# A change to a kernel

A Trainium2 kernel in raw Bass. Each change is traced through the code before it is run; then its result is given, and at the end why.

## The inputs

From the reference program:

~~~python
D_MODEL = 1024
BATCH = 1
SEQ = 512
DEPTH = 4
CHUNK = 64
N_META = 16
N_MIXERS = 3
N_POOL_LAYERS = (DEPTH + 2) // 3
N_DIFF_LAYERS = (DEPTH + 1) // 3
N_CONV_LAYERS = DEPTH // 3
POOL_WINDOWS = (2, 4, 8, 16)
POOL_GROUP = D_MODEL // len(POOL_WINDOWS)
DA_HEADS = 8
DA_HEAD_DIM = D_MODEL // (2 * DA_HEADS)
Q_BLOCK = 128
REL_BUCKETS = 32
REL_MAX_DIST = 128
CONV_WIDTH = 31
FFN_HIDDEN = ((8 * D_MODEL + 3 * 256 - 1) // (3 * 256)) * 256
RMS_EPS = 1e-6
LN_EPS = 1e-5
SUBLN_EPS = 1e-5
kernel_name = 'hybrid_pool_diffattn_conformer_trunk'
_drawn_inputs = setup_inputs
def setup_inputs(seed: int = 0) -> dict:
    key = jax.random.key(seed)
    ks = jax.random.split(key, 32)
    D, F = D_MODEL, FFN_HIDDEN
    return {
        'x': _normal(ks[0], (BATCH, SEQ, D), 1.0),
        'meta_tokens': _normal(ks[1], (N_META, D), 1.0),
        'norm_mix_g': 1.0 + _normal(ks[2], (DEPTH, D), 0.05),
        'norm_ffn_g': 1.0 + _normal(ks[3], (DEPTH, D), 0.05),
        'final_norm_g': 1.0 + _normal(ks[4], (D,), 0.05),
        'rel_bias_table': _normal(ks[5], (REL_BUCKETS, DA_HEADS), 0.5),
        'pool_w': _normal(ks[6], (N_POOL_LAYERS, len(POOL_WINDOWS), POOL_GROUP, POOL_GROUP), POOL_GROUP ** -0.5),
        'pool_b': _normal(ks[7], (N_POOL_LAYERS, D), 0.02),
        'pool_scale': 0.5 + _normal(ks[8], (N_POOL_LAYERS, D), 0.05),
        'attn_w_qkv': _normal(ks[9], (N_DIFF_LAYERS, D, 3 * D), D ** -0.5),
        'attn_w_o': _normal(ks[10], (N_DIFF_LAYERS, D, D), D ** -0.5),
        'attn_lambda_q1': _normal(ks[11], (N_DIFF_LAYERS, DA_HEAD_DIM), 0.1),
        'attn_lambda_k1': _normal(ks[12], (N_DIFF_LAYERS, DA_HEAD_DIM), 0.1),
        'attn_lambda_q2': _normal(ks[13], (N_DIFF_LAYERS, DA_HEAD_DIM), 0.1),
        'attn_lambda_k2': _normal(ks[14], (N_DIFF_LAYERS, DA_HEAD_DIM), 0.1),
        'attn_subln_g': 1.0 + _normal(ks[15], (N_DIFF_LAYERS, 2 * DA_HEAD_DIM), 0.05),
        'conv_w_in': _normal(ks[16], (N_CONV_LAYERS, D, 2 * D), D ** -0.5),
        'conv_b_in': _normal(ks[17], (N_CONV_LAYERS, 2 * D), 0.02),
        'conv_dw_w': _normal(ks[18], (N_CONV_LAYERS, CONV_WIDTH, D), CONV_WIDTH ** -0.5),
        'conv_dw_b': _normal(ks[19], (N_CONV_LAYERS, D), 0.02),
        'conv_ln_g': 1.0 + _normal(ks[20], (N_CONV_LAYERS, D), 0.05),
        'conv_ln_b': _normal(ks[21], (N_CONV_LAYERS, D), 0.02),
        'conv_w_out': _normal(ks[22], (N_CONV_LAYERS, D, D), D ** -0.5),
        'conv_b_out': _normal(ks[23], (N_CONV_LAYERS, D), 0.02),
        'ffn_w_gate': _normal(ks[24], (DEPTH, D, F), D ** -0.5),
        'ffn_w_up': _normal(ks[25], (DEPTH, D, F), D ** -0.5),
        'ffn_w_down': _normal(ks[26], (DEPTH, F, D), F ** -0.5),
    }
def setup_inputs(seed=0):
    import zlib
    import numpy as np
    out = dict(_drawn_inputs(seed))
    spreads = {}
    factors = {'conv_b_in': 6.062, 'conv_dw_b': 3.624, 'conv_ln_b': 6.416, 'conv_b_out': 4.35}
    for name, (base, spread) in spreads.items():
        noise = np.random.default_rng([zlib.crc32(name.encode()), seed]).standard_normal(out[name].shape)
        drawn = base * np.exp(spread * noise) if base else spread * noise
        out[name] = __import__('jax').numpy.asarray(drawn.astype(out[name].dtype))
    for name, factor in factors.items():
        out[name] = (out[name] * factor).astype(out[name].dtype)
    return out
~~~

## The kernel

This version passes the check below. Parts that the changes do not touch are left out, as marked.

~~~python
import itertools
import math
from contextlib import ExitStack
import numpy as np
import concourse.bass as bass
from concourse import mybir
F32 = mybir.dt.float32
F32R = mybir.dt.float32r
I32 = mybir.dt.int32
ALU = mybir.AluOpType
ACT = mybir.ActivationFunctionType
ds = bass.ds
P = 128
D = 1024
SEQ = 512
META = 16
TOK = META + SEQ
HALF = TOK // 2
# ... lines 19 to 21 left out
HEADS = 8
# ... lines 23 to 46 left out
QT = SEQ // P
RMS_EPS, LN_EPS, SUBLN_EPS = 1e-6, 1e-5, 1e-5
LAM_INIT = 0.8 - 0.6 * math.exp(-0.3 * 1)
SLOT = 1024
# ... lines 51 to 82 left out
ROWS = 50
# ... lines 84 to 108 left out
    cols, first = [], {}
    def phase(name, sizes):
        first[name] = len(cols)
# ... lines 112 to 139 left out
class Memory:
    def __init__(self, nc, ctx):
# ... lines 142 to 152 left out
        self.ident = new("ident", [P, P])
# ... lines 154 to 156 left out
        self.rstd = new("rstd", [P, TOK])
        self.sumsq = new("sumsq", [P, TOK])
        self.square = new("square", [P, TOK])
# ... lines 160 to 166 left out
        self.rms_eps = self.lam_s[:, 6:7]
# ... lines 168 to 207 left out
        self.bias = new("bias", [P, HEADS * TOK])
# ... lines 209 to 223 left out
        self.om_work = new("om_work", [P, P])
# ... lines 225 to 247 left out
        self.o_r = new("o_r", [P, 5])
# ... lines 249 to 253 left out
        self.o_diag_lo = self.w_lo[:, 2:4, EARLY * P:SLOT]
# ... lines 255 to 279 left out
        self.out_rows = new("out_rows", [P, QT, D])
        self.gain_rows = new("gain_rows", [P, D])
        self.out_squares = new("out_squares", [P, D])
class Semaphores:
    def __init__(self, sem):
# ... lines 285 to 301 left out
        self.lo_ready = sem("lo_ready")
        self.negated = sem("negated")
        self.cv_added = sem("cv_added")
        self.lo_added = [sem(f"lo_added{n}") for n in range(2)]
# ... lines 306 to 308 left out
        self.token_sums = sem("token_sums")
        self.diag_ready = sem("diag_ready")
        self.rstd_sums = sem("rstd_sums")
        self.rstd_ready = sem("rstd_ready")
        self.rooted = sem("rooted")
# ... lines 314 to 343 left out
        self.turned_hi = sem("turned_hi")
        self.turned_lo = sem("turned_lo")
        self.pv_done = sem("pv_done")
        self.o_copied = sem("o_copied")
        self.o_squares = sem("o_squares")
# ... lines 349 to 354 stand in the diff
        self.o_normed = sem("o_normed")
        self.o_hi_ready = sem("o_hi_ready")
        self.o_lo_ready = sem("o_lo_ready")
        self.qk_meta_copied = sem("qk_meta_copied")
        self.v_meta_copied = sem("v_meta_copied")
# ... lines 360 to 424 left out
def group_of(h):
    return GROUPS.get(h) if isinstance(h, int) else None
# ... lines 427 to 440 left out
def trunk(nc, a, out):
    cols, first = plan()
    tiles = len(cols)
    ctx = ExitStack()
    with ctx:
# ... lines 446 to 457 left out
        def halves(ap, half=HALF):
            return ap if half == SEQ else ap.rearrange("p (b n) -> p b n", b=2)
        def banks(b, half):
            return ps[:, b, 0:SEQ] if half == SEQ else ps[:, b:b + 2, 0:half]
# ... lines 462 to 484 left out
        def _(sp):
# ... lines 486 to 505 left out
            def free(off, i, per):
                if off >= SLOTS:
                    sp.wait_ge(s.lo_ready, off + i * per - SLOTS + 1)
# ... lines 509 to 529 left out
            def load_ffn(layer):
                wg, wu, wd = (a[name][layer] for name in ("ffn_w_gate", "ffn_w_up", "ffn_w_down"))
                part0, down0 = first[f"part{layer}"], first[f"down{layer}"]
                def load_product_pair(i, q):
                    f0 = HEAD_F + 2 * q
                    for slot, (w, f) in enumerate(((wg, f0 + 1), (wg, f0), (wu, f0 + 1), (wu, f0))):
                        if q in (0, 2 * MID_PARTS):
                            sp.wait_ge(s.lo_ready, i * 4 + (part0 + 2 * q + slot + 1))
# ... lines 538 to 603 left out
        def _(pool):
# ... lines 605 to 610 left out
            pool.affine_select(out=m.ident[:, :], in_=m.ident[:, :], compare_op=ALU.not_equal, fill=1.0, base=0,
# ... lines 612 to 633 left out
            diagonal = m.ident[:, :].rearrange("p (o c) -> p o c", o=1).to_broadcast([P, 4, P])
# ... lines 635 to 638 left out
            def sum_squares(r, hn):
                wait(pool, s.token_sums, r)
                wait(pool, s.rstd_ready, r)
# ... lines 642 to 647 left out
                with pool.Fori(0, NB) as d:
                    if r in SUMS_OF_SQUARES:
                        pool.wait_ge(s.square_ready, d + (squares_before(r) + 1))
                        square = blk({R_FFN1: m.o_square, R_FFN2: m.cv_square}.get(r, m.x_square), d)
                    else:
                        pool.wait_ge(s.h_ready, d + (NB * hn + 1))
                        pool.tensor_tensor(m.square[:, :], blk(m.h, d), blk(m.h, d), ALU.mult)
                        pool.drain()
                        square = m.square[:, :]
                    pool.tensor_tensor(m.sumsq[:, :], m.sumsq[:, :], square, ALU.add).then_inc(s.sumsq_ready, 1)
# ... lines 658 to 660 left out
            for i0, n, b in bucket_runs():
                last = pool.tensor_copy(m.rel[:, i0:i0 + n], m.table[:, b:b + 1].to_broadcast([HEADS, n]))
# ... lines 663 to 667 left out
            pool.dma_start(m.bias[:, :].rearrange("p (h n) -> p h n", h=HEADS),
# ... lines 669 to 672 left out
            pool.memset(m.om_work[:, :], 0.0)
# ... lines 674 to 676 left out
            for hd in range(HEADS):
                at = slice(hd * META, (hd + 1) * META)
                pool.dma_start(m.bias_meta[at, at],
                               bass.AP(rel_dram.tensor, hd * P * REL_PITCH - REL0, [[REL_PITCH - 1, META], [1, META]]))\
                    .then_inc(s.bias_in, 16)
            pool.wait_ge(s.bias_in, 16 * (1 + HEADS))
            for hd in range(HEADS):
                pool.memset(m.bias[0:CHUNK, hd * TOK + BIAS0 + CHUNK:(hd + 1) * TOK], MASKED)
            pool.drain()
            pool.tensor_copy(m.bias_cur[:, :], m.bias[:, 0:TOK]).then_inc(s.bias_cur_ready, 1)
            def row_factors(hd):
                x, r, t, v = m.o_x[:, :], m.o_r[:, :], m.o_t[:, :], m.o_v[:, :]
                pool.wait_ge(s.o_guessed, hd + 1)
                for step in range(2):
# ... lines 691 to 698 left out
                        pool.drain()
                        pool.tensor_scalar(t, t, 1.0, 1.875, ALU.mult, ALU.add)
                    else:
                        pool.tensor_scalar(t, t, -0.5, 1.5, ALU.mult, ALU.add)
# ... lines 703 to 710 stand in the diff
                    e.then_inc(s.o_diagonal, 1)
                    return
                pool.tensor_copy(m.o_r_hi[:, :], m.o_r[:, :])
# ... lines 714 to 719 stand in the diff
                row_factors(hd - 1)
            with pool.Fori(1, HEADS - 2) as hd:
                next_head(hd)
            for hd in (HEADS - 2, HEADS - 1):
                next_head(hd)
# ... lines 725 to 727 left out
                pool.wait_ge(s.cv_ready, c + 1)
                if c > 0:
                    pool.wait_ge(s.cv_added, 16 * c)
                pool.dma_start(m.cv_sum[:, :], blk(m.cv, c), accum_op=ALU.add).then_inc(s.cv_added, 16)
# ... lines 732 to 745 stand in the diff
                if c > 1:
                    add_channels(c - 2)
            add_channels(NB - 2)
            sum_squares(R_FFN2, H_CONV)
# ... lines 750 to 760 left out
        def _(pe):
# ... lines 762 to 779 left out
            def sum_squares(square):
                for j, d in enumerate(LN_SUMS):
# ... lines 782 to 785 left out
                    for n, t in enumerate((0, 128, 256, 384, TOK - P)):
                        at = j * 5 + n
                        mm = pe.matmul(ps[:, 7, at:at + P], blk(square, d, t, P), m.ones[:, :], start=True, stop=True)
# ... lines 789 to 795 left out
            def spread_rstd(r):
                pe.wait_ge(s.diag_ready, spreads(r) + 1)
                for hf in range(2):
                    mm = pe.matmul(ps[:, 6 + hf, 0:HALF], m.ones[:, :], m.square[:, hf * HALF:(hf + 1) * HALF],
                                   start=True, stop=True)
                mm.then_inc(s.rstd_sums, 1)
            def pool_layer(name, which, r, yn, hn):
                t0 = first[name]
                def rows_times_weights(i, groups=range(4)):
                    base = 2 * (i % 4)
                    rows = TILE_ROWS[i]
                    if i == 3 and r not in SUMS_OF_ROWS:
                        pe.wait_ge(s.rstd_ready, r + 1)
                    if i == 4:
                        pe.wait_ge(s.z_ready, TILES * which + 1)
                    for g in groups:
                        if i == 0:
                            pe.wait_ge(s.lo_ready, t0 + g + 1)
# ... lines 814 to 881 left out
            def pair_layer(name, n, e0, r, yn, hn, t0, half, conv=False, pooled=None):
                tile0 = first[name]
                def head_by_blocks():
# ... lines 885 to 899 left out
                    pe.wait_ge(s.lo_ready, tile0 + 2)
# ... lines 901 to 912 left out
                def pairs(i, head, pars=range(2)):
                    for par in pars:
# ... lines 915 to 921 left out
                        for c in range(2):
# ... lines 923 to 925 left out
                            if head and par == 1 and c == 1:
                                pe.wait_ge(s.rstd_ready, r + 1)
                            pe.wait_ge(s.lo_ready, i * 4 + (t + 1))
# ... lines 929 to 949 left out
            def out_layer(name, hn, x_hi, x_lo, split, per_round, ready, ready0, entry, t0=0, half=HALF):
                tile0 = first[name]
                per = per_round * len(split)
                def round_of(i, head):
                    for g in range(per_round):
# ... lines 955 to 960 left out
                        for c, n in enumerate(split):
                            t = tile0 + g * len(split) + c
                            pe.wait_ge(s.lo_ready, i * per + (t + 1))
# ... lines 964 to 973 left out
            def conv_out():
# ... lines 975 to 980 left out
                for g in range(4):
                    pe.wait_ge(s.lo_ready, tile0 + g + 1)
# ... lines 983 to 987 left out
                for g in range(NB):
                    if g >= 4:
                        pe.wait_ge(s.lo_ready, tile0 + g + 1)
# ... lines 991 to 993 left out
            def ffn(layer, r, yn, hn, t0=0, half=HALF, pooled=None):
# ... lines 995 to 1034 left out
                def part(i, j):
# ... lines 1036 to 1043 left out
                    for d in range(4):
                        if d % 2 == 0:
                            pe.wait_ge(s.lo_ready, i * 4 + (t + d // 2 + 1))
# ... lines 1047 to 1062 left out
                    for d in range(4, NB):
                        if d % 2 == 0:
                            pe.wait_ge(s.lo_ready, i * 4 + (t + d // 2 + 1))
                            pe.wait_ge(s.part_read, i * 4 + (parts0 + 4 * j + d // 2 - 1))
                        block_of(d, 0, 4)
                def down():
# ... lines 1069 to 1076 left out
                    for d in range(2):
                        pe.wait_ge((s.snaps, s.c11_ready)[d], 2 * done)
                        pe.wait_ge(s.lo_ready, down0 + d + 1)
# ... lines 1080 to 1084 left out
                    for d in range(2, NB):
                        pe.wait_ge(s.lo_ready, down0 + d + 1)
# ... lines 1087 to 1089 left out
                def down_rows():
# ... lines 1091 to 1093 left out
                    def rows_of(i, b, k0, k1):
# ... lines 1095 to 1101 left out
                        for k in range(k0, k1):
                            pe.wait_ge(s.lo_ready, down0 + k + 1)
# ... lines 1104 to 1138 left out
            def project(h, par, c, k0, k1):
                head = isinstance(h, int) and h == 0
                tile0 = first["attn"]
                if k0 == 0:
                    if head and c == 0:
# ... lines 1144 to 1146 left out
                    elif not head:
# ... lines 1148 to 1150 left out
                for k in range(k0, k1):
                    t = tile0 + (c if c < 2 else 2 + k // 4)
                    kk = k if c < 2 else k % 4
                    if kk == 0:
                        pe.wait_ge(s.lo_ready, h * 4 + (t + 1))
                    if head and c == 0:
# ... lines 1157 to 1184 left out
            def first_scores(h, par):
                score(h, par, 0)
                score(h, par, 1)
                if group_of(h):
                    score_meta(h)
            def turn_weights(h, tiles_j):
                for n, j in enumerate(tiles_j):
                    w = (m.weights0, m.weights1)[j % 2]
                    pe.wait_ge(s.weights_ready, tile_number(h, j) + 1)
                    for i in range(j + 1):
                        col = (i * len(tiles_j) + n) * P
                        pe.transpose(ps[:, 7, col:col + P], w[:, META + i * P:META + (i + 1) * P], m.ident[:, :])
                    mm = pe.transpose(ps[:, 6, n * P:(n + 1) * P], w[:, 0:P], m.ident[:, :])
                return mm
            def weights_times_v(h):
# ... lines 1200 to 1206 left out
                if group_of(h):
# ... lines 1208 to 1211 left out
            def o_sums(h):
# ... lines 1213 to 1216 left out
                if group_of(h):
                    mm = pe.matmul(ps[:, 6, QT:QT + 1], m.om_work[:, :], m.ones[:, 0:1], start=True, stop=True)
                mm.then_inc(s.turned, 1)
            def spread_factors(h):
# ... lines 1221 to 1224 left out
                            pe.wait_ge(s.o_diag_rest, 1)
                        mm = pe.matmul(ps[:, 7, j0 * P:j1 * P], m.ones[:, :], m.o_diag[:, j0 * P:j1 * P], start=True, stop=True)
                else:
                    for n, diagonal in enumerate((m.o_diag_hi, m.o_diag_lo)):
# ... lines 1229 to 1234 stand in the diff
                for i in range(QT):
                    pe.transpose(ps[:, 7, i * P:(i + 1) * P], m.v[:, META + i * P:META + (i + 1) * P], m.ident[:, :])
                mm = pe.transpose(ps[:, 6, 0:P], m.v[:, 0:P], m.ident[:, :])
                if group_of(h):
                    pe.wait_ge(s.v_meta_copied, h + 1)
                    mm = pe.transpose(ps[:, 6, P:2 * P], m.v_meta[:, :], m.ident[:, :])
# ... lines 1241 to 1243 left out
            def out_early(g, k):
                tile = first["attn_out"] + g
                if k == 0:
                    pe.wait_ge(s.lo_ready, tile + 1)
# ... lines 1248 to 1269 left out
            def out_late(g):
                tile = first["attn_out"] + NB + g // 2
                if g % 2 == 0:
                    pe.wait_ge(s.lo_ready, tile + 1)
# ... lines 1274 to 1288 left out
            def turn_last_weights(h):
                banks67_free(h + 2, "w3")
                mm = turn_weights(h, (3,))
                if group_of(h):
                    pe.wait_ge(s.weights_ready, tile_number(h, QT) + 1)
                    mm = pe.transpose(ps[:, 6, P:2 * P], m.weights_meta[:, :], m.ident[:, :])
                mm.then_inc(s.turned, 1)
            def attention_step(h, par, proj, mid, old):
                h1, h2 = h - 1, h - 2
# ... lines 1298 to 1301 left out
                if old:
                    turn_last_weights(h2)
# ... lines 1304 to 1311 left out
                if old:
                    pe.wait_ge(s.scores_read, tile_number(h1, QT if group_of(h1) else 1) + 1)
                    pe.wait_ge(s.turned_lo, turn_number(h, "w3") + 1)
                    weights_times_v(h2)
# ... lines 1316 to 1320 left out
                if old:
                    banks67_free(h, "sums")
                    o_sums(h2)
                if mid:
                    if old:
                        pe.wait_ge(s.o_copied, h2 + 1)
# ... lines 1327 to 1343 left out
            def attention_last_scores():
                h, h1, h2 = HEADS, HEADS - 1, HEADS - 2
# ... lines 1346 to 1359 left out
                pe.wait_ge(s.o_copied, h2 + 1)
# ... lines 1361 to 1373 left out
            def attention_end():
                h2 = HEADS - 1
                turn_last_weights(h2)
                some_early(3)
                pe.wait_ge(s.turned_lo, turn_number(HEADS + 1, "w3") + 1)
                weights_times_v(h2)
                some_early(3)
                banks67_free(HEADS + 1, "sums")
                o_sums(h2)
                some_early(5)
                banks67_free(HEADS + 1, "o")
                spread_factors(h2)
# ... lines 1386 to 1393 left out
            for i, n in enumerate(TILE_ROWS):
# ... lines 1395 to 1397 left out
                for d in range(NB):
                    mm = pe.transpose(ps[:, 2 * (i % 3) + d // 4, (d % 4) * P:(d % 4) * P + n],
                                      m.x_rows[0:n, i, d * P:(d + 1) * P], m.ident[0:n, 0:n])
# ... lines 1401 to 1403 left out
            for d in range(NB):
                mm = pe.transpose(ps[:, 7, d * ROWS:(d + 1) * ROWS], m.vec_rows[:, d * P:(d + 1) * P],
                                  m.ident[0:ROWS, 0:ROWS])
# ... lines 1407 to 1421 left out
            pair_layer("conv_in", NB, 2 * HEAD_F, R_CONV, Y_CONV, H_FFN1, 0, HALF, conv=True)
# ... lines 1423 to 1443 left out
        def ahead(name, n_groups, per_group, rounds):
            t0 = first[name]
            def tiles_of(last, g):
                shift = (rounds - 1) * (n_groups // rounds) * per_group if last else 0
# ... lines 1448 to 1452 left out
        def _(act):
# ... lines 1454 to 1460 left out
                act.activation(m.w_hi[:, slot, 0:n], m.w_raw[:, slot, 0:n], ACT.Copy).then_inc(s.hi_ready, 1)
            def y_hi(d, hn, yn, row, t0, n):
                act.wait_ge(s.h_ready, d + (NB * hn + 1))
                act.activation(blk(m.y_hi, d, t0, n), blk(m.h, d, t0, n), ACT.Copy, scale=vec_col(row, d))\
# ... lines 1465 to 1472 stand in the diff
                    act.activation(blk(square, d), blk(src, d), ACT.Square).then_inc(s.square_ready, 1)
            def negative_hi(t):
                act.activation(m.w_lo[:, t % SLOTS, :], m.w_raw[:, t % SLOTS, :], ACT.Copy, scale=-1.0)\
                   .then_inc(s.negated, 1)
# ... lines 1477 to 1492 stand in the diff
                one(n_rounds - 1, True)
            def pool_layer(name, which, r, y_in, hn, yn, row):
                tile0 = first[name]
                if name == "pool0":
# ... lines 1497 to 1506 left out
                def add_bias(d):
                    act.wait_ge(s.y_ready, NB * y_in + d + 1)
                    act.activation(blk(m.h, d), blk(m.h, d), ACT.Identity, bias=m.pool_bs[:, which, d:d + 1])\
# ... lines 1510 to 1514 left out
                for i in range(TILES):
# ... lines 1516 to 1520 left out
                    act.activation(m.z_hi[0:n, i, :].rearrange("p (b n) -> p b n", b=2), ps[0:n, base:base + 2, :],
                                   ACT.Copy, scale=m.tok_r[0:n, i:i + 1]).then_inc(s.z_hi_ready, 1)
# ... lines 1523 to 1648 left out
            def exponentials(h, j):
# ... lines 1650 to 1658 left out
                for c in range(2):
                    e = act.activation(scores[rows, c, 0:keys], scores[rows, c, 0:keys], ACT.Exp,
                                       bias=neg_max[rows, c:c + 1], accum_out=m.row_sum[rows, 5 * c + j:5 * c + j + 1])
                e.then_inc(s.exps_ready, 1)
            def weights_hi(h, what, j0, j1, group=None):
                act.wait_ge(s.turned, turn_number(h, what) + 1)
                n, last = j1 + 1 - j0, j1 + 1
# ... lines 1666 to 1715 left out
            def attention_step(h, proj, mid, old):
                h1, h2 = h - 1, h - 2
# ... lines 1718 to 1805 left out
            act.activation(m.lam_s[:, 2:4], m.lam_s[:, 0:2], ACT.Exp).then_inc(s.lam_exps, 1)
# ... lines 1807 to 1833 left out
            def clear_edges():
# ... lines 1835 to 1837 left out
                for t in (m.u_hi, m.u_lo):
                    act.activation(t[:, :, :, 0], m.ident[:, 0:4].rearrange("p (a b) -> p a b", a=2), ACT.Copy, scale=0.0)
                act.wait_ge(s.vec_lo_ready, 1)
            def conv_gate(c):
# ... lines 1842 to 1849 left out
                for tap in range(tensor_taps(c)):
                    for dst, w in ((m.tap_hi, m.vec_hi), (m.tap_lo, m.vec_lo)):
                        e = act.activation(dst[:, par, LAST_TAPS - tap, :], m.diag[:, :], ACT.Copy,
                                           scale=w[:, ds(c * ROWS + (ROW_DW + tap), 1)].bitcast(F32))
                e.then_inc(s.taps_ready, 1)
                act.wait_ge(s.pairs_read, c + (2 * HEAD_F + 1))
                act.activation(m.cv_sig[:, :], m.cv_gate[:, :], ACT.Sigmoid, bias=vec_col(ROW_CONV_IN + 1, c))\
# ... lines 1857 to 1866 left out
            act.wait_ge(s.tile_used, first["conv_in"])
            act.activation(m.vec_hi[:, :], m.vec[:, :], ACT.Copy).then_inc(s.vec_hi_ready, 1)
            rounds("conv_in", NB, 2, NB // 2, conv_gate, True, negate=True)
            act.wait_ge(s.conv_done, NB - 1)
            swap_odd(NB - 2, 0)
            for g in (2, 3):
                split_hi(first["conv_out"] + g, 0, 0, SLOT)
# ... lines 1874 to 1876 left out
            for c in range(NB):
                act.wait_ge(s.cv_scaled, c + 1)
                act.activation(blk(m.cv, c), blk(m.cv, c), ACT.Silu, scale=vec_col(ROW_LNG, c),
                               bias=vec_col(ROW_LNB, c)).then_inc(s.cv_silu_ready, 1)
# ... lines 1881 to 1885 left out
            rounds("conv_out", NB, 1, 2, conv_out, True, 2, {2: [(first["up2"] - 4 + c, SLOT) for c in range(2)], 3: []})
# ... lines 1887 to 1889 left out
            for i in range(QT):
# ... lines 1891 to 1896 left out
                act.activation(m.out_rows[:, i, 0:SEQ], m.out_rows[:, i, 0:SEQ], ACT.Copy, scale=m.tok_r[:, i:i + 1])\
                    .then_inc(s.first_ready, 1)
        @block.vector
        def _(dve):
            def split_lo(t, i, per, n):
                if n == 0:
                    return
                slot = t % SLOTS
                dve.wait_ge(s.hi_ready, i * per + (t + 1))
                dve.tensor_tensor(m.w_lo[:, slot, 0:n], m.w_raw[:, slot, 0:n],
                                  m.w_hi[:, slot, 0:n].bitcast(F32), ALU.subtract).then_inc(s.lo_ready, 1)
# ... lines 1908 to 1928 left out
                rsqrt_seed(x, r)
                rsqrt_steps(x, r, m.tok_t[:, 0:n])
            def add_squares(r, j, square):
                dve.wait_ge(s.square_ready, squares_before(r) + 2 * j + 2)
# ... lines 1933 to 1947 stand in the diff
                sums = m.tok_x[:, 0:n] if r in SUMS_OF_ROWS else ps[:, 7, 0:n]
                if r in SUMS_OF_PAIRS:
                    sums = m.tok_x[:, 0:n]
                    dve.tensor_reduce(out=sums, in_=ps[:, 7, 0:n * len(LN_SUMS)].rearrange("p (j n) -> p n j", n=n),
                                      axis=mybir.AxisListType.X, op=ALU.add)
                    dve.drain()
                e = dve.tensor_scalar(m.tok_x[:, 0:n], sums, 1.0 / D, eps, ALU.mult, ALU.add)
                if not spread:
                    e.then_inc(s.rstd_ready, 1)
# ... lines 1957 to 1960 left out
                for i in range(QT):
                    dve.tensor_scalar(m.square[:, i * P:(i + 1) * P], m.ident[:, :], m.tok_r[:, i:i + 1], None,
                                      ALU.mult)
                dve.tensor_scalar(m.square[:, QT * P:TOK], m.ident[:, P - META:P], m.tok_r[:, QT:QT + 1], None,
# ... lines 1965 to 1968 left out
                dve.tensor_copy(halves(m.rstd[:, :]), banks(6, HALF)).then_inc(s.rstd_ready, 1)
                dve.drain()
            def rounds(name, groups, per_group, n_rounds, epilogue, before=None, early=0, first_part=None, given=None,
                       split=True):
                tiles_of = ahead(name, groups, per_group, n_rounds)
                per_round = groups // n_rounds
                def one(i, last, head=False):
                    for g in range(per_round):
                        if first_part and early:
                            first_part(i * per_round + g)
                        for t, n in given[g] if last and given and g in given else tiles_of(last, g):
                            if split and not (last and g < early):
                                split_lo(t + (early if head else 0), i, per_round * per_group, n)
                        if first_part and not early:
                            first_part(i * per_round + g)
                        if head and g == 0 and before:
                            before()
                        epilogue(i * per_round + g)
                begin = 0
                if before or early:
                    one(0, False, True)
                    begin = 1
                if begin < n_rounds - 1:
                    with dve.Fori(begin, n_rounds - 1) as i:
                        one(i, False)
                one(n_rounds - 1, True)
            def pool_layer(name, which, r, yn, hn, row):
# ... lines 1996 to 2003 left out
                if name == "pool0":
                    for c in (0, 1):
                        split_lo(tile0 + c, 0, 0, cols[tile0 + c])
                    for d in range(NB):
                        y_lo(d, Y_POOL0, ROW_MIX + 0, 0, TOK)
                        if d in (1, 3):
                            split_lo(tile0 + (3 + d) // 2, 0, 0, cols[tile0 + (3 + d) // 2])
# ... lines 2011 to 2015 left out
                if name == "pool0":
                    dve.wait_ge(s.lam_in, 16 * 4)
                    for n in range(2):
                        dve.drain()
                        e = dve.tensor_tensor_reduce(out=m.lam_prod[:, :], in0=m.lam_rows[:, 2 * n, :],
                                                     in1=m.lam_rows[:, 2 * n + 1, :], scale=1.0, scalar=0.0, op0=ALU.mult,
# ... lines 2022 to 2031 left out
                split_lo(tile0 + 4, 0, 0, cols[tile0 + 4])
                add_windows(0)
                split_lo(tile0 + 5, 0, 0, cols[tile0 + 5])
# ... lines 2035 to 2040 left out
            def out_rounds(name, per_group, n_rounds, half, t0, bank_bias, yn, row, sets=(0, 4), early=0, given=None,
                           before_low=None):
                def add(d):
# ... lines 2044 to 2047 left out
                    hd = halves(blk(m.h, d, t0, SEQ if half == SEQ else 2 * half), half)
# ... lines 2049 to 2061 left out
            def ffn(layer, r, yn, row, t0=0, half=HALF):
# ... lines 2063 to 2182 left out
                def tile_lo(i, j, c):
                    dve.wait_ge(s.hi_ready, i * 4 + (part0 + 4 * j + c + 1))
                    dve.tensor_tensor(m.w_lo[:, c, :], m.w_raw[:, c, :], m.w_hi[:, c, :].bitcast(F32), ALU.subtract)\
                       .then_inc(s.lo_ready, 1)
                def add_part(i, j, c):
                    dve.wait_ge(s.tile_used, i * 4 + (part0 + 4 * j + c + 1))
                    hd = m.h[:, 2 * c * TOK:(2 * c + 2) * TOK].rearrange("p (d t) -> p d t", d=2)[:, :, t0:t0 + n]
                    if half == SEQ:
                        src = ps[:, 4 * (c % 2):4 * (c % 2) + 2, 0:SEQ]
                    else:
                        hd = hd.rearrange("p d (b n) -> p d b n", b=2)
                        src = ps[:, 4 * (c % 2):4 * (c % 2) + 4, 0:half].rearrange("p (d b) n -> p d b n", d=2)
                    dve.tensor_tensor(hd, src, hd, ALU.add).then_inc(s.part_read, 1)
# ... lines 2196 to 2229 left out
                if layer == 3:
                    for c in range(SLOTS, LAST_F):
                        at = slice((c - SLOTS) * SLOT, (c - SLOTS + 1) * SLOT)
                        dve.wait_ge(s.hi_ready, down0 + c + 1)
                        dve.tensor_tensor(m.y_lo[:, at], m.w_raw[:, (down0 + c) % SLOTS, :], m.y_hi[:, at].bitcast(F32),
                                          ALU.subtract).then_inc(s.lo_ready, 1)
# ... lines 2236 to 2243 left out
            def row_maxima(h, par, j):
# ... lines 2245 to 2247 left out
                dve.wait_ge(s.scores_done, tile_number(h, j if j > 1 else QT if group_of(h) else 1) + 1)
# ... lines 2249 to 2298 left out
            def weights_lo(h, what, j0, j1, group=None):
                dve.wait_ge(s.turned_hi, split_number(h, what) + 1)
                n, last = j1 + 1 - j0, j1 + 1
# ... lines 2302 to 2312 left out
                dve.tensor_tensor(m.wtm[STRIP:STRIP + META, j0:last, :],
                                  ps[0:META, 6, 0:(last - j0) * P].rearrange("p (j e) -> p j e", e=P),
                                  m.wtm[0:META, j0:last, :].bitcast(F32), ALU.subtract).then_inc(s.turned_lo, 1)
            def guess_factors(h, step):
                dve.wait_ge(s.turned, turn_number(step, "sums") + 1)
                n = QT + bool(group_of(h))
# ... lines 2319 to 2322 left out
                rsqrt_seed(m.o_x[:, :], m.o_r[:, :]).then_inc(s.o_guessed, 1)
                if not (isinstance(h, int) and h == HEADS - 1):
                    return
                rsqrt_steps(m.o_x[:, :], m.o_r[:, :], m.o_t[:, :])
                dve.drain().then_inc(s.o_rooted, 1)
                for j in range(DVE_TILES):
                    e = dve.tensor_scalar(m.o_diag[:, j * P:(j + 1) * P], m.ident[:, :], m.o_r[:, j:j + 1], None, ALU.mult)
                e.then_inc(s.o_diagonal, 1)
            def norm_rows(h, step):
                dve.wait_ge(s.turned, turn_number(step, "o") + 1)
                if group_of(h):
# ... lines 2334 to 2343 left out
            def om_lo(h):
                a, b = GROUPS[h]
                hi, lo = (t[:, :].rearrange("p (h t) -> p h t", h=HEADS)[:, a:b, 0:META] for t in (m.o_hi, m.o_lo))
                dve.wait_ge(s.om_hi_ready, sum(g <= h for g in GROUPS))
                dve.tensor_tensor(lo, m.om_raw[:, group_cols(h)].rearrange("p (h t) -> p h t", t=META), hi.bitcast(F32),
                                  ALU.subtract).then_inc(s.om_ready, 1)
            def add_early(g):
                dve.wait_ge(s.tile_used, first["attn_out"] + g + 1)
                hd = halves(blk(m.h, g))
                dve.tensor_tensor(hd, banks(EARLY_BANKS[g], HALF), hd, ALU.add).then_inc(s.part_added, 1)
            def add_late(g):
# ... lines 2355 to 2358 left out
                hd = halves(blk(m.h, g))
                dve.tensor_tensor(hd, banks(LATE_BANKS[g], HALF), hd, ALU.add).then_inc(s.h_ready, 1)
            def read_projection(h, par, c, x, scale):
                dve.wait_ge(s.tile_used, h * 4 + (first["attn"] + (1, 2, 4)[c]))
                dve.scalar_tensor_tensor(out=halves(x[:, :]), in0=banks(proj_banks(par, c), HALF), scalar=scale,
                                         in1=halves(m.rstd[:, :]), op0=ALU.mult, op1=ALU.mult)\
                   .then_inc(s.qkv_read, 1)
            def v_lo(h, h1):
# ... lines 2367 to 2369 left out
                if group_of(h1):
# ... lines 2371 to 2373 left out
            def attention_step(h, par, mid, old):
                h1, h2 = h - 1, h - 2
                t0 = first["attn"]
                if mid:
                    split_lo(t0 + 1, h, 4, SLOT)
                    row_maxima(h1, par, 0)
                    row_maxima(h1, par, 1)
                    if group_of(h1):
                        meta_maxima(h1)
                if old:
                    weights_lo(h, "w3", 3, 3, h2 if group_of(h2) else None)
                if not (isinstance(h, int) and h <= 2):
                    o_lo(h - 3)
                split_lo(t0 + 2, h, 4, 512)
                if mid:
                    combine(h1, 0)
                    combine(h1, 1)
                    if group_of(h1):
# ... lines 2392 to 2398 left out
                split_lo(t0 + 3, h, 4, 512)
                if old:
                    guess_factors(h2, h)
                if mid:
                    row_maxima(h1, par, 2)
                split_lo(t0 + 4, h, 4, SLOT)
                read_projection(h, par, 1, m.k, 1.0)
                if mid:
                    dve.wait_ge(s.turned, turn_number(h, "w01") + 1)
                    combine(h1, 2)
                    weights_lo(h, "w01", 0, 1)
# ... lines 2410 to 2419 stand in the diff
                    dve.wait_ge(s.qk_hi_ready, h * 2 + (c + 1))
                    dve.tensor_tensor(m.qk_lo[:, c, :], x[:, :], m.qk_hi[:, c, :].bitcast(F32), ALU.subtract)\
                       .then_inc(s.qk_ready, 1)
                read_projection(h, par, 2, m.v, 1.0)
            def attention_last_scores():
                h, h1, h2 = HEADS, HEADS - 1, HEADS - 2
                out0 = first["attn_out"]
                o_lo(h - 3)
                split_lo(out0 + 1, 0, 0, EARLY * P)
# ... lines 2429 to 2434 left out
                split_lo(out0 + 2, 0, 0, EARLY * P)
# ... lines 2436 to 2439 left out
                guess_factors(h2, h)
                row_maxima(h1, 0, 2)
                split_lo(out0 + 3, 0, 0, EARLY * P)
# ... lines 2443 to 2447 left out
                norm_rows(h2, h)
                split_lo(out0 + 4, 0, 0, EARLY * P)
# ... lines 2450 to 2452 left out
                split_lo(out0 + 5, 0, 0, EARLY * P)
            def attention_end():
                h, h2 = HEADS + 1, HEADS - 1
                out0 = first["attn_out"]
                o_lo(h - 3)
                weights_lo(h, "w3", 3, 3, h2)
                for c in (6, 7):
                    split_lo(out0 + c, 0, 0, EARLY * P)
                add_early(4)
                guess_factors(h2, h)
                add_early(5)
                split_lo(out0 + NB, 0, 0, 512)
                norm_rows(h2, h)
                om_lo(h2)
                o_lo(h2)
                add_early(6)
                split_lo(out0 + NB + 1, 0, 0, 512)
                add_early(7)
                for c in range(2, LATE_TILES):
                    split_lo(out0 + NB + c, 0, 0, 512)
# ... lines 2473 to 2504 left out
            for d in range(NB):
# ... lines 2506 to 2508 left out
                if d in (3, 5):
                    split_lo(first["up1"] + d // 5, 0, 0, SLOT)
# ... lines 2511 to 2515 left out
            dve.tensor_tensor(m.diag[:, :], m.ident[:, 0:GROUP], m.ident[:, GROUP:P], ALU.add)
# ... lines 2517 to 2527 left out
            def conv_block(c):
# ... lines 2529 to 2531 left out
                r2 = halves(m.rstd[:, :])
                dve.wait_ge(s.tile_used, c * 2 + (first["conv_in"] + 2))
                dve.tensor_tensor(halves(m.cv_gate[:, :]), banks(base + 2, HALF), r2, ALU.mult)\
                   .then_inc(s.pairs_read, 1)
                dve.tensor_tensor(halves(m.cv_a[:, :]), banks(base, HALF), r2, ALU.mult)
# ... lines 2537 to 2556 left out
                                          m.u_hi[:, par, :, 1:PLANE].bitcast(F32),
                                          ALU.subtract).then_inc(s.u_lo_ready, 1)
                    if n == 5 and not (isinstance(c, int) and c == 0):
                        add_products(c - 1, 1 - par)
                dve.drain()
# ... lines 2562 to 2567 stand in the diff
            add_products(NB - 1, 1)
            dve.wait_ge(s.lo_ready, first["conv_out"] + 2)
            split_lo(first["conv_out"] + 2, 0, 0, SLOT)
            dve.wait_ge(s.cv_sums, 1)
            dve.tensor_scalar(halves(m.cv_mean[:, :]), banks(4, HALF), 1.0 / D, None, ALU.mult)
# ... lines 2573 to 2578 left out
            rstd_of(R_LN, LN_EPS, before_copy=lambda: split_lo(first["conv_out"] + 3, 0, 0, SLOT))
# ... lines 2580 to 2583 left out
            for c in range(NB):
                dve.tensor_tensor(blk(m.cv, c), blk(m.cv, c), m.rstd[:, :], ALU.mult).then_inc(s.cv_scaled, 1)
# ... lines 2586 to 2589 left out
            out_rounds("conv_out", 1, 2, HALF, 0, ROW_CONV_OUT, Y_FFN2, ROW_FFN + 2, (0, 2, 4, 6), 2,
                       {2: [(first["up2"] - 4 + c, SLOT) for c in range(2)], 3: []})
# ... lines 2592 to 2595 left out
            for i in range(QT):
# ... lines 2597 to 2600 left out
                dve.tensor_scalar(x, m.row_parts[:, 2 * i:2 * i + 1], 1.0 / D, RMS_EPS, ALU.mult, ALU.add)
                dve.drain()
                dve.wait_ge(s.row_summed, 2 * i + 2)
                dve.scalar_tensor_tensor(out=x, in0=m.row_parts[:, 2 * i + 1:2 * i + 2], scalar=1.0 / D, in1=x,
# ... lines 2605 to 2613 left out
def kernel(**inputs):
# ... lines 2615 to 2621 left out
    out = nc.dram_tensor("out_rows_dram", (1, SEQ, D), F32, kind="ExternalOutput").ap()
# ... lines 2623 to 2625 left out
~~~

## The check

Each version is built for the chip and then run in the instruction-level simulator with its race detector on. The run must end, and the outputs must be finite and agree with the reference within bounds. A version can fail by a data race, a semaphore race, a deadlock, NaN or inf, wrong values, a read of memory that it has not written, or a refusal by the build. The simulator fills memory that was never written with NaN and refuses most reads of bytes that still belong to an earlier tile.

## Change 1, to the kernel above

~~~diff
--- before.py
+++ after.py
@@ -349,6 +349,7 @@
         self.o_guessed = sem("o_guessed")
         self.o_diagonal = sem("o_diagonal")
         self.o_rooted = sem("o_rooted")
+        self.om_diagonal = sem("om_diagonal")
         self.o_diag_rest = sem("o_diag_rest")
         self.o_r_split = sem("o_r_split")
         self.ones_rounded = sem("ones_rounded")
@@ -703,8 +704,6 @@
                     pool.drain()
                     pool.tensor_tensor(r, t, r, ALU.mult)
                     pool.drain()
-                if group_of(hd):
-                    pool.tensor_scalar(m.om_work[:, :], m.ident[:, :], m.o_r[:, QT:QT + 1], None, ALU.mult)
                 if isinstance(hd, int) and hd == HEADS - 2:
                     for j in range(QT):
                         e = pool.tensor_scalar(m.o_diag[:, j * P:(j + 1) * P], m.ident[:, :], m.o_r[:, j:j + 1], None, ALU.mult)
@@ -714,6 +713,9 @@
                 pool.drain()
                 pool.tensor_tensor(m.o_r_lo[:, :], m.o_r[:, :], m.o_r_hi[:, :].bitcast(F32), ALU.subtract)\
                     .then_inc(s.o_r_split, 1)
+                if group_of(hd):
+                    pool.tensor_scalar(m.om_work[:, :], m.ident[:, :], m.o_r[:, QT:QT + 1], None, ALU.mult)\
+                        .then_inc(s.om_diagonal, 1)
             def next_head(hd):
                 pool.wait_ge(s.scores_read, tile_number(hd - 1, QT - 1) + 1)
                 pool.tensor_copy(m.bias_cur[:, :], m.bias[:, ds(hd * TOK, TOK)]).then_inc(s.bias_cur_ready, 1)
@@ -732,14 +734,15 @@
             def add_raw(c):
                 for n in range(2):
                     slot = (first["conv_in"] + 2 + n) % SLOTS if c % 2 == 0 else (first["conv_in"] + n) % SLOTS
-                    pool.wait_ge(s.negated, 2 * c + n + 1)
+                    pool.wait_ge(s.negated, 2 * c + n - 1)
                     pool.dma_start(m.w_lo[:, slot, :], m.w_raw[:, slot, :], accum_op=ALU.add).then_inc(s.lo_added[n], 16)
                 for n in range(2):
-                    pool.wait_ge(s.lo_added[n], 16 * (c + 1))
+                    pool.wait_ge(s.lo_added[n], 16 * c)
                     pool.drain().then_inc(s.lo_ready, 1)
-            pool.wait_ge(s.lo_ready, first["conv_in"] + 2)
+            pool.wait_ge(s.lo_ready, first["conv_in"] + 4)
             for c in range(NB):
-                add_raw(c)
+                if c > 0:
+                    add_raw(c)
                 if c == 0:
                     pool.memset(m.cv_sum[:, :], 0.0)
                     pool.drain()
@@ -1229,6 +1232,8 @@
                         mm = pe.matmul(ps[:, 7, 0:QT * P], m.ones_r[:, :], diagonal, start=n == 0, stop=n == 1)
                 if group_of(h):
                     cols = group_cols(h)
+                    if h < HEADS - 1:
+                        pe.wait_ge(s.om_diagonal, 1)
                     mm = pe.matmul(ps[:, 6, 0:cols.stop - cols.start], m.ones[:, :], m.om_work[:, cols], start=True, stop=True)
                 mm.then_inc(s.turned, 1)
             def turn_v(h):
@@ -1465,8 +1470,10 @@
                    .then_inc(s.y_hi_ready, 1)
             def root(r):
                 act.wait_ge(s.token_sums, r + 1)
-                act.activation(halves(m.square[:, :]), banks(6, HALF), ACT.Sqrt, scale=1.0 / D, bias=m.rms_eps)\
-                   .then_inc(s.rooted, 1)
+                log = halves(m.square[:, :])
+                act.activation(log, banks(6, HALF), ACT.Ln, scale=1.0 / D, bias=m.rms_eps)
+                act.drain()
+                act.activation(log, log, ACT.Exp, scale=-0.5).then_inc(s.rooted, 1)
             def squares(ready, ready0, src, square):
                 for d in range(NB):
                     act.wait_ge(ready, ready0 + d + 1)
@@ -1477,16 +1484,16 @@
             def rounds(name, groups, per_group, n_rounds, epilogue, peel=False, early=0, given=None, negate=False):
                 tiles_of = ahead(name, groups, per_group, n_rounds)
                 per_round = groups // n_rounds
-                def one(i, last, ahead=0):
+                def one(i, last, ahead=0, head=False):
                     for g in range(per_round):
                         for t, n in given[g] if last and given and g in given else tiles_of(last, g):
                             if not (last and g < early):
                                 split_hi(t + ahead, i, per_round * per_group, n)
-                                if negate:
+                                if negate and not (head and g == 0):
                                     negative_hi(t)
                         epilogue(i * per_round + g)
                 if peel:
-                    one(0, False, early)
+                    one(0, False, early, True)
                 if int(peel) < n_rounds - 1:
                     with act.Fori(int(peel), n_rounds - 1) as i:
                         one(i, False)
@@ -1933,15 +1940,13 @@
                 a, b = blk(square, 2 * j), blk(square, 2 * j + 1)
                 dve.tensor_tensor(a, a, b, ALU.add).then_inc(s.square_pairs, 1)
             def rstd_of_root(r):
-                ms, g, t = (halves(x[:, :]) for x in (m.square, m.rstd, m.square))
+                g, t = (halves(x[:, :]) for x in (m.square, m.rstd))
                 dve.wait_ge(s.rooted, roots(r) + 1)
-                dve.reciprocal(g, ms)
-                dve.drain()
                 dve.scalar_tensor_tensor(out=t, in0=banks(6, HALF), scalar=D * RMS_EPS, in1=g, op0=ALU.add, op1=ALU.mult)
                 dve.drain()
                 dve.scalar_tensor_tensor(out=t, in0=t, scalar=-0.5 / D, in1=g, op0=ALU.mult, op1=ALU.mult)
                 dve.drain()
-                dve.scalar_tensor_tensor(out=g, in0=t, scalar=1.5, in1=g, op0=ALU.add, op1=ALU.mult).then_inc(s.rstd_ready, 1)
+                dve.scalar_tensor_tensor(out=t, in0=t, scalar=1.5, in1=g, op0=ALU.add, op1=ALU.mult).then_inc(s.rstd_ready, 1)
                 dve.drain()
             def rstd_of(r, eps, n=5, spread=True, before_copy=None):
                 dve.wait_ge(s.token_sums, r + 1)
@@ -2410,10 +2415,10 @@
                     row_maxima(h1, par, 3)
                 if old:
                     norm_rows(h2, h)
+                if old and group_of(h2):
+                    om_lo(h2)
                 if mid:
                     combine(h1, 3)
-                if old and group_of(h2):
-                    om_lo(h2)
                 if mid:
                     weights_lo(h, "w2", 2, 2)
                 for c, x in enumerate((m.q, m.k)):
@@ -2562,6 +2567,8 @@
                 dve.tensor_tensor(sums[0], sums[0], sums[1], ALU.add)
             def conv_start():
                 dve.memset(m.cv_u[:, 0:UPAD], 0.0)
+                for c in (2, 3):
+                    split_lo(first["conv_in"] + c, 0, 0, SLOT)
                 rstd_of_root(R_CONV)
             rounds("conv_in", NB, 2, NB // 2, conv_block, conv_start, split=False)
             dve.drain()
~~~

### Trace

1. Hunks in order.
- New semaphore `om_diagonal`.
- `row_factors`: the `m.om_work` write moves from before the `HEADS - 2` branch to after `o_r_split`, and increments `om_diagonal`.
- `add_raw`: its counts drop by one channel, the starting wait becomes `first["conv_in"] + 4`, and c=0 is skipped.
- PE `spread_factors`: it waits `om_diagonal` for groups below `HEADS - 1`.
- ACT `root`: Sqrt becomes Ln, drain, Exp in `m.square`.
- ACT `rounds`: the head's g=0 no longer negates.
- DVE `rstd_of_root`: the reciprocal goes and the roles of `square` and `rstd` are exchanged.
- DVE `attention_step`: `om_lo` moves before `combine(h1, 3)`.
- DVE `conv_start`: it splits conv_in tiles 2 and 3.

2. Does the moved `om_work` write still execute? `group_of(h)` is non-None only for Python ints. Pool runs `Fori(1, HEADS - 2)` with a register, then `next_head(6)` and `next_head(7)`, which call `row_factors(5)` and `row_factors(6)`. Head 6 takes the branch ending in `return`, so the write is now unreachable for head 6. If 6 were in `GROUPS`, PE would hang.
The table itself is left out. The printed DVE `attention_step` calls `om_lo(h2)` with h at most 7, so h2 at most 5. `attention_end` calls `om_lo(7)`. The printed part of `attention_last_scores` has no such call for head 6, though lines 2450 to 2452 are left out. Heads 5 and 7 fit all the printed code, and head 5 does not return early. One increment meets the one wait for 1.

3. Is head 7 affected? `if h < HEADS - 1` excludes it from the new wait. DVE `guess_factors(7)` computes its roots, and the diagonal work is signalled through `o_rooted` and `o_diag_rest`. Its `om_work` producer is in unseen lines, but `next_head` never calls `row_factors(7)`, so the moved line was not visibly its producer.

4. Can `o_r` be overwritten before the later Pool read? The next writer is `rsqrt_seed` in `guess_factors(6)`, behind `s.turned` for "sums" of step 8. PE reaches `o_sums(6)` only after `spread_factors(5)`, which now waits for the Pool write through `om_diagonal`. The chain is Pool completion, PE wait, PE increment, DVE wait, so it holds. Pool's next writes to `o_r`, in `row_factors(6)`, come behind `o_guessed` of 7, later still. The read of `o_r` follows the drain that precedes `o_r_lo`. All Pool operands are SBUF. The earlier PE read of `om_work` in `o_sums(5)` precedes `o_guessed` 6, so the overwrite is ordered too.

5. Can PE's new wait cycle? Pool reaches `om_diagonal` directly after `o_r_split`, with no intervening wait. PE's head-5 spread needs that same factor step. No cycle.

6. `om_lo(5)` before `combine(6, 3)`. It waits `om_hi_ready`, whose ACT input `om_raw` comes from `norm_rows`, still earlier on DVE. Does ACT need `combine(6, 3)` first? Tile 3's maxima are issued before `norm_rows`, so its exponentials can run. The weights from combine 3 feed `turn_last_weights`, which belongs to the next step. "w2" needs combine 2. ACT's exact order is left out, but no printed consumer closes a cycle.

7. Convolution slots. `add_raw` uses tiles `first+2+n` for even c and slots `first+n` for odd c, consistent with tiles `first+2+2c+n` and four slots. So c=0 covered tiles 2 and 3, exactly those DVE now splits. c=1 covers 4 and 5, a middle c=4 covers 10 and 11, and c=7 covers 16 and 17, the first two conv_out tiles.

8. Counts. ACT skips two negations at head g=0. At c=1 `negated` waits are 1 and 2; at c=4, 7 and 8; at c=7, 13 and 14, with 14 in total. `lo_added[n]` waits are 16, 64 and 112, matching 1, 4 and 7 DMAs on each semaphore. A wait cannot pass on a partial DMA: the next DMA on the same semaphore is issued only after the previous full count was waited for. That respects the Trainium skill's DMA page on sharing a semaphore.

9. `lo_ready` has two incrementing engines. DVE adds tiles 2 and 3 in `conv_start`, giving `first+4`. Pool's first increment follows `wait_ge(s.lo_ready, first["conv_in"] + 4)`. DVE increments again only after waiting for `conv_out + 2`, which is `first + 18`: 4 plus 14 Pool increments. Every value has one ordered source.

10. Does DVE write `w_lo` slots 2 and 3 safely? `split_lo` waits `hi_ready` `first+3` and `first+4`. ACT previously wrote those same `w_lo` slots at this point. ACT's `wait_ge(s.tile_used, first["conv_in"])` before `rounds` says every earlier tile has been consumed, and the `hi_ready` wait carries that to DVE. SP's raw reload waits on `lo_ready`, so it follows the DVE read.

11. Could these splits hold up the root forever? ACT's head runs `split_hi` for 2 and 3 before `conv_gate(0)`. Their slots belonged to tiles before conv_in, already used. The conv_in rstd wait in PE comes after tiles 0 and 1 only. Thus DVE reaches `rstd_of_root(R_CONV)` without needing channel 0's end.

12. Root arithmetic. ACT forms ln(sum/D + eps), then exp(-0.5·ln), which is the reciprocal root. A drain separates the two, so the PSUM read and SBUF write are finished before Exp. `rooted` rides on Exp, so DVE's read of bank 6 cannot overlap Ln's. Inputs are positive and eps is the existing bias column. Exp with default bias is already used for `lam_s`.

13. DVE: g is `square`, t is `rstd`. t=(sum+D·eps)·g, t=-0.5/D·t·g, then t=(t+1.5)·g. This is one Newton step, its result in `m.rstd`, the buffer consumers read. Table error of order 1e-5 is squared away. The drains remain between dependent instructions. `rstd` was overwritten at the same point before, by the reciprocal; `square` is last read by the instruction carrying `rstd_ready`, as before. The stt has one PSUM input only. Closed by the final line's `out=t`.

14. Weighing. The most exposed point is the `om_work` move past a return, closed for head 5 by the `hd == HEADS - 2` test and by PE's `om_diagonal` wait; it depends on an unseen table that the surrounding calls constrain. Next is the mixed `lo_ready` production, closed by the `first["conv_in"] + 4` wait. No printed line gives a fault, so the forecast is a pass.

Verdict before the run: it passes the check (chance of passing: 86 in 100).

### Result

The version passed the check.

## Why change 1 passed

A near version failed with a data race:

~~~text
RaceCondition: Single-core race (core 0)
READ(square_61) without proper synchronization with prior op WRITE(square_61) which is Activation instruction #56, but this READ is only synchronized with Activation instructions through #50.
Prior Instruction I-13611 : ACT Activation wait:S[token_sums]>=2 out=[dt.float32@square_61_set:[[528, 128], [1, 528]]] in=[dt.float32@ps_set+3072:[[4096, 128], [512, 2], [1, 264]], dt.float32@lam_s_66_set+6:[[8, 128], [1, 1]], 0.0009765625, 0] func=ActivationFunctionType.Ln 
[cut]
~~~

From that version to this one:

~~~diff
--- before.py
+++ after.py
@@ -1473,5 +1473,6 @@
                 log = halves(m.square[:, :])
                 act.activation(log, banks(6, HALF), ACT.Ln, scale=1.0 / D, bias=m.rms_eps)
-                act.activation(halves(m.rstd[:, :]), log, ACT.Exp, scale=-0.5).then_inc(s.rooted, 1)
+                act.drain()
+                act.activation(log, log, ACT.Exp, scale=-0.5).then_inc(s.rooted, 1)
             def squares(ready, ready0, src, square):
                 for d in range(NB):
@@ -1940,5 +1941,5 @@
                 dve.tensor_tensor(a, a, b, ALU.add).then_inc(s.square_pairs, 1)
             def rstd_of_root(r):
-                g, t = (halves(x[:, :]) for x in (m.rstd, m.square))
+                g, t = (halves(x[:, :]) for x in (m.square, m.rstd))
                 dve.wait_ge(s.rooted, roots(r) + 1)
                 dve.scalar_tensor_tensor(out=t, in0=banks(6, HALF), scalar=D * RMS_EPS, in1=g, op0=ALU.add, op1=ALU.mult)
@@ -1946,5 +1947,5 @@
                 dve.scalar_tensor_tensor(out=t, in0=t, scalar=-0.5 / D, in1=g, op0=ALU.mult, op1=ALU.mult)
                 dve.drain()
-                dve.scalar_tensor_tensor(out=g, in0=t, scalar=1.5, in1=g, op0=ALU.add, op1=ALU.mult).then_inc(s.rstd_ready, 1)
+                dve.scalar_tensor_tensor(out=t, in0=t, scalar=1.5, in1=g, op0=ALU.add, op1=ALU.mult).then_inc(s.rstd_ready, 1)
                 dve.drain()
             def rstd_of(r, eps, n=5, spread=True, before_copy=None):
~~~

The easiest place to break is `root`, where two dependent ACT instructions now share `m.square`. Ln writes `log`, and Exp reads it on the same engine. `act.drain()` keeps this right: it waits for ACT to go idle, so Ln's write has landed before Exp reads.

The near version lacks that line. Its message names Ln, "ACT Activation wait:S[token_sums]>=2", as the writer of `square_61`, instruction #56. The later READ is synchronized only through #50. The reading instruction is cut off. It is likely Exp, because DVE overwrites `m.square` before reading it there.

The rule comes from the message, and the skill supports it: same-engine issue order does not make a read after write safe, while a drain waits for the engine to go fully idle. The skill measured stale reads on other operand forms. Whether this Ln and Exp pair reads stale data on a chip is not run.

Exp now writes in place. The DVE hunks match this with g as `m.square`, t as `m.rstd` and the last result in `out=t`, so consumers still read `m.rstd`. `rooted` rides on Exp and orders DVE behind it.

The trace in hindsight. The forecast was right, and step 12 decided it: the drain separates Ln from Exp. Step 13 correctly followed the exchanged buffers.

Step 11 is false in "comes after tiles 0 and 1 only". The code waits at `head and par == 1 and c == 1`, after the par 1, c 0 block, which likely uses tile 2 (the line setting `t` is left out). The conclusion stands, since DVE splits tiles 2 and 3 before the root.

Step 2's "PE would hang" is false if 5 and 6 were both groups, since 5's increment already meets the wait for 1.

Steps 2, 3, 6 and 11 lean on left-out lines; step 13's 1e-5 omits Ln's error. The pass settles, for the simulator, the `GROUPS` and ACT order doubts. Counts 14, 112 and 18 recount correctly.

To carry over. When one ScalarE activation is split into two with an intermediate buffer, check for a drain or semaphore wait between the write and the read, and that the consumer reads the buffer holding the final result.
